# A change to a kernel

A Trainium2 kernel in raw Bass. Each change is traced through the code before it is run; then its result is given, and at the end why.

## The inputs

From the reference program:

~~~python
D_MODEL = 1024
BATCH = 1
SEQ = 2048
DEPTH = 1
ATT_HEADS = 8
ATT_KV_HEADS = 2
HEAD_DIM = 64
ATT_WIDTH = ATT_HEADS * HEAD_DIM
KV_WIDTH = ATT_KV_HEADS * HEAD_DIM
IDX_HEADS = 8
IDX_DIM = 64
TOPK_MAX = 256
Q_BLOCK = 128
ROPE_THETA = 500000.0
ROPE_FRACTION = 4
HG_HEADS = 4
HG_KDIM = 128
HG_VDIM = 128
HG_FWIDTH = HG_HEADS * HG_KDIM
HG_WIDTH = HG_HEADS * HG_VDIM
CHUNK = 64
MIX_WIDTH = ATT_WIDTH + HG_WIDTH
D_FF = ((-(-8 * D_MODEL // 3) + 255) // 256) * 256
NORM_EPS = 1e-6
IN_SPLITS = (ATT_WIDTH, KV_WIDTH, KV_WIDTH, IDX_HEADS * IDX_DIM, IDX_DIM, IDX_HEADS,
             HG_FWIDTH, HG_FWIDTH, HG_WIDTH, HG_WIDTH)
IN_WIDTH = sum(IN_SPLITS)
kernel_name = "hymba_dsa_hgrn2_sandwich_layer"
_drawn_inputs = setup_inputs
def setup_inputs(seed: int = 0) -> dict:
    key = jax.random.key(seed)
    ks = jax.random.split(key, 13)
    f32 = jnp.float32
    def w(k, shape, fan_in):
        return jax.random.normal(k, shape, f32) * (fan_in ** -0.5)
    def gain(k, shape):
        return 1.0 + 0.02 * jax.random.normal(k, shape, f32)
    return {
        "x": jax.random.normal(ks[0], (BATCH, SEQ, D_MODEL), f32),
        "norm_pre_mix": gain(ks[1], (DEPTH, D_MODEL)),
        "w_in": w(ks[2], (DEPTH, D_MODEL, IN_WIDTH), D_MODEL),
        "w_out": w(ks[3], (DEPTH, MIX_WIDTH, D_MODEL), MIX_WIDTH),
        "norm_post_mix": gain(ks[4], (DEPTH, D_MODEL)),
        "hg_lower_bound": jax.random.normal(ks[5], (DEPTH + 1, HG_FWIDTH), f32),
        "hg_out_norm": gain(ks[6], (DEPTH, HG_WIDTH)),
        "norm_pre_ffn": gain(ks[7], (DEPTH, D_MODEL)),
        "w_gate": w(ks[8], (DEPTH, D_MODEL, D_FF), D_MODEL),
        "w_up": w(ks[9], (DEPTH, D_MODEL, D_FF), D_MODEL),
        "w_down": w(ks[10], (DEPTH, D_FF, D_MODEL), D_FF),
        "norm_post_ffn": gain(ks[11], (DEPTH, D_MODEL)),
    }
def setup_inputs(seed=0):
    import zlib
    import numpy as np
    out = dict(_drawn_inputs(seed))
    spreads = {}
    factors = {'norm_post_mix': 3.496,
     'hg_out_norm': 3.459,
     'norm_pre_ffn': 3.443,
     'norm_post_ffn': 4.894}
    for name, (base, spread) in spreads.items():
        noise = np.random.default_rng([zlib.crc32(name.encode()), seed]).standard_normal(out[name].shape)
        drawn = base * np.exp(spread * noise) if base else spread * noise
        out[name] = __import__('jax').numpy.asarray(drawn.astype(out[name].dtype))
    for name, factor in factors.items():
        out[name] = (out[name] * factor).astype(out[name].dtype)
    return out
~~~

## The kernel

This version passes the check below. Parts that the changes do not touch are left out, as marked.

~~~python
from contextlib import ExitStack
import numpy as np
import concourse.bass as bass
from concourse import mybir
F32 = mybir.dt.float32
F32R = mybir.dt.float32r
BF16 = mybir.dt.bfloat16
ALU = mybir.AluOpType
ACT = mybir.ActivationFunctionType
AX_X = mybir.AxisListType.X
P = 128
T, D = 2048, 1024
NB = T // P
KD = D // P
HEADS, KV, HD = 8, 2, 64
# ... lines 16 to 19 left out
HG, HK = 4, 128
# ... lines 21 to 27 left out
IN_W = sum(SPLITS)
CHUNKS = [(HQ0 + 342 * n, 342) for n in range(5)] + [(HQ0 + 1710, 338)] + [(338 * n, 338) for n in range(4)]
NC_IN = len(CHUNKS)
NH_IN = 6
CW = 342
W_AT = [KD * sum(w for _, w in CHUNKS[:n]) for n in range(NC_IN)]
# ... lines 34 to 37 left out
LEVELS = (64, 32, 16, 8, 4, 2, 1)
NM = len(LEVELS) + 1
# ... lines 40 to 42 left out
def shape_constants():
    t = np.arange(P)
    ident = np.eye(P, dtype=np.float32)
    sums = np.zeros((P, NM + 1, P), np.float32)
    pick = np.zeros((P, NM, P), np.float32)
    u, tt = t[:, None], t[None, :]
    for n, h in enumerate(LEVELS):
        mid = (tt // (2 * h)) * 2 * h + h
        sums[:, n] = np.where(tt >= mid, (u >= mid) & (u <= tt), (u > tt) & (u < mid))
        pick[:, n] = (u // (2 * h) == tt // (2 * h)) & (u % (2 * h) < h) & (tt % (2 * h) >= h)
    sums[:, NM - 1] = u <= tt
    sums[:, NM] = u > tt
    pick[:, NM - 1] = u == tt
    causal = np.where(tt <= u, 0.0, NEG).astype(np.float32)
    half = ROPE
    inv = THETA ** (-np.arange(half, dtype=np.float32) / np.float32(half))
    ang = np.arange(T, dtype=np.float32)[:, None] * inv[None, :].astype(np.float32)
    rope = np.stack([np.cos(ang), np.sin(ang)], 1).astype(np.float32)
# ... lines 61 to 80 stand in the diff
        def psum(name, shape):
            return ctx.enter_context(nc.psum_tensor(name, shape, F32))
        def sem(name):
            return ctx.enter_context(nc.semaphore("p_" + name))
        h_hi = sb("h_hi", [P, KD, 4 * P], F32R)
        h_lo = sb("h_lo", [P, KD, 4 * P], F32R)
# ... lines 87 to 90 left out
        xt = sb("xt", [P, 3, D])
# ... lines 92 to 99 left out
        pick = sb("pick", [P, NM, P])
        lb = sb("lb", [P, 2, HG * HK])
        g_hg = sb("g_hg", [P, HG * HK])
        row = sb("row_h", [P, 2, IN_W - HQ0])
        sig = sb("sig", [P, 3, 512])
        hq = sb("hq", [P, 512])
        hk = sb("hk", [P, 512])
        gg = sb("gg", [P, 512])
        fg = sb("fg", [P, 512])
        fg_hi = sb("fg_hi", [P, 512], F32R)
        fg_lo = sb("fg_lo", [P, 512], F32R)
        khat = sb("khat", [P, 512])
        lbw = khat
        hqT = sb("hqT", [P, HG, P])
        hkT = sb("hkT", [P, HG, P])
        decay = sb("decay", [P, 2, NM, P])
# ... lines 116 to 121 stand in the diff
        osq = sb("osq", [P, HG, HK], BF16)
        hss = sb("hss", [P, HG])
        hvar = sb("hvar", [P, HG])
        hrstd = sb("hrstd", [P, HG])
        mix = sb("mix_h", [P, HG * HK])
        SA = psum("SA_p", [P, 2, 1024])
        PJ = psum("PJ", [P, 3, 512])
        SD = psum("SD", [P, 512])
        first_in, w_in, const_in = sem("first_in"), sem("w_in"), sem("const_in")
        x_in = [sem(f"x_in{n}") for n in range(3)]
        row_in = [sem("row_in0"), sem("row_in1")]
        ss_ready, rstd_ready, xn_ready = sem("ss_ready"), sem("rstd_ready"), sem("xn_ready")
        h_hi_ready = sem("h_hi_ready")
        w_hi_ready, w_lo_ready = sem("w_hi_ready"), sem("w_lo_ready")
# ... lines 136 to 147 stand in the diff
        use, reader = {}, []
        def enter(key, who):
            use[key] = len(reader)
            reader.append(who)
        def enter_turns(first, end):
            for n in range(first, end):
                if n in turned_after:
                    enter(("xT", turned_after[n]), "dve")
        enter(("xT", 0), "dve")
        enter(("xT", 1), "dve")
        enter_turns(0, begin[0])
        for b in range(NB):
            ends = [begin[b]] + [slot_end(b, k) for k in range(SLOTS)]
            for k, what in enumerate((("hqk", "tail"), ("decay0",), ("decay1",), ("level0",), ("decay2",),
                                      ("level1",), ("decay3",), ("level2",), ("level3", "kv"))):
# ... lines 163 to 165 left out
        def pair(key):
            return SA[:, use[key] % 2, :]
        def wait_pair_read(eng, n):
            done = reader[:n + 1].count(reader[n])
            eng.wait_ge(sa_free_act if reader[n] == "act" else sa_free_dve, done)
        def wait_pair_free(eng, key):
            if use[key] >= 2:
                wait_pair_read(eng, use[key] - 2)
        def wait_pair_full(eng, key):
            eng.wait_ge(sa_full, use[key] + 1)
        def linker(eng, step):
            count = [0]
            def link(ins):
                count[0] += 1
                ins.then_inc(step, 1)
                eng.wait_ge(step, count[0])
            return link
        def heads(ap, n=HG):
            return ap.rearrange("p (h t) -> p h t", h=n)
# ... lines 185 to 191 stand in the diff
        def _(sp):
# ... lines 193 to 217 stand in the diff
            load_w(0)
            load_x(1)
            load_x(2)
            sp.dma_start(am[:].rearrange("p a m t -> p (a m t)")[:, 0:(NM + 1) * P], a["c_sums"].rearrange("p m t -> p (m t)"))\
              .then_inc(const_in, 16)
            sp.dma_start(pick[:], a["c_pick"]).then_inc(const_in, 16)
            for n in range(2):
                sp.dma_start(lb[:, n, :], a["hg_lower_bound"][n:n + 1, :].broadcast_to([P, 512])).then_inc(const_in, 16)
            sp.dma_start(g_hg[:], a["hg_out_norm"].broadcast_to([P, 512])).then_inc(const_in, 16)
            load_x(3)
            load_w(1)
# ... lines 229 to 237 stand in the diff
                store(n)
            for half in stored:
                sp.wait_ge(half, 16 * NPROD // 4)
            sp.wait_ge(mix_stored, 16 * NB)
        @block.gpsimd
        def _(pool):
            g = nc.gpsimd
            link = linker(pool, pool_step)
            link(g.memset(mhalf[:], -0.5))
            def root(t):
                s = slice(t % 4, t % 4 + 1)
                pool.wait_ge(ss_ready, t + 1)
                link(g.tensor_scalar(var[:, s], ss[:, s], 1.0 / D, EPS, ALU.mult, ALU.add))
                g.tensor_tensor(rstd[:, s], var[:, s], mhalf[:, 0:1], ALU.pow).then_inc(rstd_ready, 1)
            def dense(first, end):
# ... lines 253 to 296 stand in the diff
                    pool.wait_ge(hg_half, b)
                link(g.tensor_scalar(hvar[:], hss[:], 1.0 / HK, EPS, ALU.mult, ALU.add))
# ... lines 299 to 333 stand in the diff
            def square(t):
                act.wait_ge(x_in[t % 3], 16 * (t // 3 + 1))
                if t >= 4:
                    act.wait_ge(rstd_ready, t - 3)
                if t >= 1:
                    act.wait_ge(ss_ready, t)
                s.activation(junk[:], xt[:, t % 3, :], ACT.Square, accum_out=ss[:, t % 4:t % 4 + 1]).then_inc(ss_ready, 1)
            def split_hi(t):
                wait_pair_full(act, ("xT", t))
                s.activation(h_hi[:, :, t % 4 * P:(t % 4 + 1) * P], heads(pair(("xT", t)), KD), ACT.Copy)\
# ... lines 344 to 348 left out
            def evacuate(n):
                act.wait_ge(tile_done, n + 1)
                if n % 2 == 0 and n >= 4:
                    act.wait_ge(stored[n // 2 % 2], 16 * (n // 4))
                w = width(chunk_of(n))
                s.activation(stage[:, n // 2 % 2, n % 2, 0:w], PJ[:, n % 3, 0:w], ACT.Copy).then_inc(staged, 1)
            def dense(first, end):
                for n in range(first, end):
                    if n in normed_at:
                        square(normed_at[n])
                    evacuate(n)
                    if n in turned_after:
                        split_hi(turned_after[n])
                    if n % 4 == 0 and chunk_of(n) + 1 < NPROD // 4:
                        next_hi(chunk_of(n) + 1)
            def gates(b):
                act.wait_ge(row_in[b % 2], 16 * (b // 2 + 1))
                if b >= 1:
                    act.wait_ge(gg_ready, b)
                r = row[:, b % 2, :]
                s.activation(sig[:, 0:2, :], heads(r[:, 0:1024], 2), ACT.Tanh, scale=0.5)
                s.activation(sig[:, 2, :], r[:, H_ROW["g"]:H_ROW["g"] + 512], ACT.Tanh, scale=0.5).then_inc(sig_ready, 1)
            def log_gates(b):
                act.wait_ge(hk_ready, b + 1)
                s.activation(fg[:], fg[:], ACT.Ln).then_inc(logf_ready, 1)
                act.wait_ge(logf_ready, b + 1)
                s.activation(fg_hi[:], fg[:], ACT.Copy).then_inc(fg_hi_ready, 1)
            def opening(b):
                wait_pair_full(act, ("hqk", b))
                s.activation(hqT[:], heads(pair(("hqk", b))[:, 0:512]), ACT.Copy, scale=0.5)
                s.activation(hkT[:], heads(pair(("hqk", b))[:, 512:1024]), ACT.Copy).then_inc(sa_free_act, 1)
                wait_pair_full(act, ("tail", b))
                s.activation(khat[:], pair(("tail", b))[:, 0:512], ACT.Exp).then_inc(sa_free_act, 1)
            def decays(b, h):
                n = HG * b + h
                wait_pair_full(act, (f"decay{h}", b))
                if n >= 2:
                    act.wait_ge(ke_ready, n - 1)
                    act.wait_ge(qe_ready, n - 1)
                s.activation(decay[:, h % 2], heads(pair((f"decay{h}", b)), NM), ACT.Exp).then_inc(sa_free_act, 1)
            def squares(b):
                act.wait_ge(ho_done, HG * (b + 1))
                if b >= 1:
                    act.wait_ge(hg_half, b)
                s.activation(osb[:], heads(SD[:]), ACT.Copy).then_inc(ho_out, 1)
# ... lines 394 to 397 left out
            def store_mix(b):
                act.wait_ge(hg_half, b + 1)
# ... lines 400 to 408 left out
            act.wait_ge(bounds_step, 1)
            s.activation(lb[:], lb[:], ACT.Exp).then_inc(bounds_step, 1)
            dense(6, 8)
            act.wait_ge(const_in, 5 * 16)
            s.activation(sums[:], am[:].rearrange("p a m t -> p (a m t)")[:, 0:(NM + 1) * P].rearrange("p (m t) -> p m t", t=P),
                         ACT.Copy).then_inc(sums_ready, 1)
# ... lines 415 to 440 left out
        def _(dve):
            v = nc.vector
            link = linker(dve, dve_step)
            def normalise(t):
                dve.wait_ge(rstd_ready, t + 1)
                x = xt[:, t % 3, :]
                v.scalar_tensor_tensor(x, x, rstd[:, t % 4:t % 4 + 1], gain[:], ALU.mult, ALU.mult).then_inc(xn_ready, 1)
            def split_lo(t):
                dve.wait_ge(h_hi_ready, t + 1)
                to = slice(t % 4 * P, (t % 4 + 1) * P)
                v.tensor_tensor(h_lo[:, :, to], heads(pair(("xT", t)), KD), h_hi[:, :, to].bitcast(F32), ALU.subtract)\
                 .then_inc(sa_free_dve, 1)
            def w_low(c):
                dve.wait_ge(w_hi_ready, c + 1)
                e = slice(0, KD * width(c))
                v.tensor_tensor(w_lo[:, c % 2, e], w_raw[:, e], w_hi[:, c % 2, e].bitcast(F32), ALU.subtract)\
                 .then_inc(w_lo_ready, 1)
            def dense(first, end):
                for n in range(first, end):
                    if n in normed_at:
                        normalise(normed_at[n])
                    if n in turned_after:
# ... lines 463 to 488 stand in the diff
                last.then_inc(sa_free_dve, 1)
                wait_pair_read(dve, use["kv", b])
            def hgrn_half(b):
                dve.wait_ge(hrstd_ready, b + 1)
                dve.wait_ge(gg_ready, b + 1)
                if b >= 1:
                    dve.wait_ge(mix_stored, 16 * b)
                for h in range(HG):
                    last = v.scalar_tensor_tensor(mix[:, h * HK:(h + 1) * HK], osb[:, h, :], hrstd[:, h:h + 1],
                                                  gg[:, h * HK:(h + 1) * HK], ALU.mult, ALU.mult)
                last.then_inc(hg_half, 1)
            link(v.memset(state[:], 0.0))
# ... lines 501 to 509 left out
            dve.wait_ge(const_in, 5 * 16)
            link(v.tensor_tensor(lbw[:], lb[:, 0, :], lb[:, 1, :], ALU.max))
            v.tensor_tensor(lb[:, 0, :], lb[:, 0, :], lbw[:], ALU.subtract)
            v.tensor_tensor(lb[:, 1, :], lb[:, 1, :], lbw[:], ALU.subtract).then_inc(bounds_step, 1)
            dense(5, 9)
            dve.wait_ge(bounds_step, 2)
# ... lines 516 to 541 stand in the diff
                dense(slot_end(b, 7), slot_end(b, 8))
            hgrn_half(NB - 1)
        @block.tensor
        def _(pe):
            t = nc.tensor
            def turn(i):
                pe.wait_ge(xn_ready, i + 1)
                wait_pair_free(pe, ("xT", i))
                for k in range(KD):
                    last = t.transpose(pair(("xT", i))[:, k * P:(k + 1) * P], xt[:, i % 3, k * P:(k + 1) * P], ident[:])
                last.then_inc(sa_full, 1)
# ... lines 553 to 560 stand in the diff
                    pe.wait_ge(staged, n - 2)
                tok, out = slice(i * P, (i + 1) * P), PJ[:, n % 3, 0:w]
                for k in range(KD):
                    e = slice(k * w, (k + 1) * w)
                    t.matmul(out, h_hi[:, k, tok], w_hi[:, u, e], start=(k == 0), stop=False)
                    t.matmul(out, h_hi[:, k, tok], w_lo[:, u, e], start=False, stop=False)
                    last = t.matmul(out, h_lo[:, k, tok], w_hi[:, u, e], start=False, stop=(k == KD - 1))
                last.then_inc(tile_done, 1)
            def dense(first, end):
                for n in range(first, end):
                    product(n)
                    if n in turned_after:
                        turn(turned_after[n])
            def opening(b):
                pe.wait_ge(hq_ready, b + 1)
# ... lines 576 to 580 left out
                pe.wait_ge(fg_lo_ready, b + 1)
                if b == 0:
                    pe.wait_ge(sums_ready, 1)
                wait_pair_free(pe, ("tail", b))
                t.matmul(pair(("tail", b))[:, 0:512], sums[:, NM, :], fg_hi[:], start=True, stop=False)
                t.matmul(pair(("tail", b))[:, 0:512], sums[:, NM, :], fg_lo[:], start=False, stop=True)\
                 .then_inc(sa_full, 1)
            def decays(b, h):
                key = (f"decay{h}", b)
                wait_pair_free(pe, key)
                for m in range(2):
                    for fg_part, start in ((fg_hi, True), (fg_lo, False)):
                        last = t.matmul(pair(key)[:, 512 * m:512 * (m + 1)], fg_part[:, h * HK:(h + 1) * HK],
                                        sums[:, 4 * m:4 * m + 4, :], start=start, stop=not start)
                last.then_inc(sa_full, 1)
            def levels(b, h):
                pe.wait_ge(qe_ready, HG * b + h + 1)
                pe.wait_ge(ke_ready, HG * b + h + 1)
                wait_pair_free(pe, (f"level{h}", b))
                out = heads(pair((f"level{h}", b)), NM)
# ... lines 601 to 615 stand in the diff
                wait_pair_free(pe, key)
                for h in range(HG):
                    last = t.matmul(pair(key)[:, h * HK:(h + 1) * HK], khat[:, h * HK:(h + 1) * HK], v[:, h, :],
                                    start=True, stop=True)
                last.then_inc(sa_full, 1)
# ... lines 621 to 623 left out
            dense(0, begin[0])
            for b in range(NB):
                opening(b)
                dense(begin[b], slot_end(b, 0))
                decays(b, 0)
                dense(slot_end(b, 0), slot_end(b, 1))
# ... lines 630 to 650 stand in the diff
    NCH = lambda b: -(-NK(b) // 512)
    pairs_of = lambda b: -(-NK(b) // 1024)
    asked, answered = (1, 4, 7), (2, 5, 8)
    own_halvings = (1, 1, 1, 0, 1, 1, 1, 1, 1)
    COUNTS = len(asked)
    with ExitStack() as ctx:
        def sb(name, shape, dt=F32):
            return ctx.enter_context(nc.sbuf_tensor(name, shape, dt))
        def psum(name, shape):
            return ctx.enter_context(nc.psum_tensor(name, shape, F32))
        def sem(name):
            return ctx.enter_context(nc.semaphore("m_" + name))
# ... lines 663 to 665 left out
        row = sb("row", [P, 2, HQ0])
# ... lines 667 to 702 left out
        const_in = sem("const_in")
# ... lines 704 to 711 left out
        sa_free_act, sa_free_dve = sem("sa_free_act"), sem("sa_free_dve")
# ... lines 713 to 719 left out
        stored = sem("stored")
        use, reader, sb_use, pt_order, idx_order, hi_order = {}, [], {}, {}, {}, {}
# ... lines 722 to 740 left out
        for b in range(NB):
            chunks = pairs_of(b + 1) if 2 <= b + 1 < NB else 0
# ... lines 743 to 755 left out
        def pair(key):
            return SA[:, use[key] % 2, :]
        def bank(key):
            return SBk[:, sb_use[key] % 2, :]
        def wait_pair_read(eng, n):
            done = reader[:n + 1].count(reader[n])
            eng.wait_ge(sa_free_act if reader[n] == "act" else sa_free_dve, done)
        def wait_pair_free(eng, key):
            if use[key] >= 2:
                wait_pair_read(eng, use[key] - 2)
        def wait_pair_full(eng, key):
            eng.wait_ge(sa_full, use[key] + 1)
# ... lines 768 to 770 left out
        def linker(eng, step):
            count = [0]
            def link(ins):
                count[0] += 1
                ins.then_inc(step, 1)
                eng.wait_ge(step, count[0])
            return link
        def heads(ap, n):
            return ap.rearrange("p (h t) -> p h t", h=n)
        block = ctx.enter_context(nc.Block())
        @block.sync
        def _(sp):
            sp.dma_start(ident[:], a["c_ident"]).then_inc(const_in, 16)
            for to, name in ((causal, "c_causal"), (rope, "c_rope")):
                sp.dma_start(to[:], a[name]).then_inc(const_in, 16)
            def load_att(b):
                if b >= 2:
                    wait_pair_full(sp, ("q", b - 2))
                sp.dma_start(row[:, b % 2, 0:HQ0], proj_d[b * P:(b + 1) * P, 0:HQ0]).then_inc(row_in[b % 2], 16)
            def store(b):
                sp.wait_ge(att_half, b + 1)
                sp.dma_start(mix_d[b * P:(b + 1) * P, 0:ATT], mix[:]).then_inc(stored, 16)
# ... lines 793 to 800 left out
            sp.wait_ge(stored, 16 * NB)
        @block.gpsimd
        def _(pool):
            g = nc.gpsimd
            link = linker(pool, pool_step)
            g.iota(iota8[:], [[1, 8]], base=0, channel_multiplier=0,
                   allow_small_or_imprecise_dtypes=True).then_inc(iota_ready, 1)
            pool.wait_ge(const_in, 3 * 16)
# ... lines 809 to 835 left out
        def _(act):
            s = nc.scalar
            def high(key):
# ... lines 839 to 843 left out
                else:
                    to = qT if what == "q" else qiT
# ... lines 846 to 858 left out
            def double(b):
                for key in openings(b):
                    if key[0] != "keys":
                        to = qT if key[0] == "q" else qiT
                        wait_pair_read(act, use[key])
                        s.activation(to[HD:P, 1], to[0:HD, 1].bitcast(F32), ACT.Copy).then_inc(doubled[key[0]], 1)
# ... lines 865 to 905 left out
        def _(dve):
            v = nc.vector
            link = linker(dve, dve_step)
# ... lines 909 to 914 left out
            dve.wait_ge(const_in, 3 * 16)
            dve.wait_ge(iota_ready, 1)
            def low(key):
                what, b = key
                dve.wait_ge(hi_out, hi_order[key] + 1)
                if what == "keys":
                    cols = slice(b * P, (b + 1) * P)
                    v.tensor_tensor(KT[HD:P, :, cols], heads(pair(key)[0:HD, 0:3 * P], 3),
                                    KT[0:HD, :, cols].bitcast(F32), ALU.subtract).then_inc(sa_free_dve, 1)
                else:
                    to = (qT if what == "q" else qiT)[0:HD]
# ... lines 926 to 929 left out
                    v.tensor_tensor(to[:, 1], heads(pair(key)[0:HD], 8), to[:, 0].bitcast(F32),
                                    ALU.subtract).then_inc(sa_free_dve, 1)
            def accumulate(b):
                for c in range(pairs_of(b)):
                    w = min(1024, NK(b) - 1024 * c)
                    to = score[:, 1024 * c:1024 * c + w]
                    for h in range(IH):
                        n = idx_order[b, c, h]
                        wait_pair_read(dve, use["idx", b, c, h])
# ... lines 939 to 941 left out
                        else:
                            ins = v.scalar_tensor_tensor(to, x, wi, to, ALU.mult, ALU.add)
# ... lines 944 to 951 left out
            def ask(t):
                v.tensor_scalar(mid[:], ends[:, 0:1], ends[:, 1:2], 0.5, ALU.add, ALU.mult).then_inc(mid_ready, 1)
# ... lines 954 to 963 left out
            def topk_part(t, part):
# ... lines 965 to 984 left out
                elif part == 10:
# ... lines 986 to 990 left out
                    v.tensor_scalar(left[:], cnt[:], -1.0, float(TOPK), ALU.mult, ALU.add).then_inc(left_ready, 1)
                    link(v.scalar_tensor_tensor(score[:, 0:NK(t)], above[:, 0:NK(t)], TAKEN, score[:, 0:NK(t)],
                                                ALU.mult, ALU.add))
                else:
# ... lines 995 to 1005 left out
                    v.tensor_scalar(bias[:, t % 2, 0:NK(t)], score[:, 0:NK(t)], 2.0 / 3 * TAKEN, NEG, ALU.is_gt,
                                    ALU.mult).then_inc(bias_ready, 1)
            def scores(b, h):
# ... lines 1009 to 1013 left out
                for p in range(pairs_of(b)):
                    key = ("att", b, h, p)
                    w = min(1024, NK(b) - 1024 * p)
                    cols = slice(1024 * p, 1024 * p + w)
                    wait_pair_full(dve, key)
                    v.tensor_tensor_reduce(prob[:, h % 2, cols], pair(key)[:, 0:w], bias[:, b % 2, cols], 1.0,
                                           TAKEN, ALU.add, ALU.max, mxp[:, h, p:p + 1]).then_inc(sa_free_dve, 1)
                wait_pair_read(dve, use[key])
                if pairs_of(b) == 2:
                    link(v.tensor_tensor(mxp[:, h, 0:1], mxp[:, h, 0:1], mxp[:, h, 1:2], ALU.max))
                v.tensor_scalar(nmx[:, h:h + 1], mxp[:, h, 0:1], -SM_SCALE, None, ALU.mult).then_inc(nmx_ready, 1)
            def attention_half(b):
                dve.wait_ge(pv_done, pt_order[b, HEADS - 1, NCH(b) - 1] + 1)
                if b >= 1:
                    dve.wait_ge(stored, 16 * b)
                link(v.reciprocal(rden[:], den[:]))
                v.tensor_tensor(mix[:, 0:512].rearrange("p (h d) -> p h d", d=HD),
                                SC[:].rearrange("p (h d) -> p h d", d=HD),
                                rden[:].unsqueeze(2).broadcast_to([P, HEADS, HD]), ALU.mult).then_inc(att_half, 1)
# ... lines 1033 to 1056 left out
        def _(pe):
            t = nc.tensor
            pe.wait_ge(const_in, 3 * 16)
# ... lines 1060 to 1075 left out
            def idx(b):
                wait_pair_read(pe, use["keys", b])
# ... lines 1078 to 1120 left out
            for b in range(NB):
                if 2 <= b + 1 < NB:
                    idx(b + 1)
                wait_pair_read(pe, use["keys", b])
# ... lines 1125 to 1135 left out
def out_phase(nc, a, mix_d, x1_d, h2_d):
    with ExitStack() as ctx:
        def sb(name, shape, dt=F32):
            return ctx.enter_context(nc.sbuf_tensor(name, shape, dt))
        def sem(name):
            return ctx.enter_context(nc.semaphore("o_" + name))
# ... lines 1142 to 1147 left out
        xt = sb("xt_o", [P, 2, D])
# ... lines 1149 to 1166 left out
        x_in = [sem("x_in0"), sem("x_in1")]
# ... lines 1168 to 1178 left out
        def tiles(eng, step):
# ... lines 1180 to 1190 left out
        def _(sp):
            def load_mix(i, u):
                sp.dma_start(mt[:, u, :], mix_d[bass.ds(i * P, P), :]).then_inc(mix_in[u], 16)
            def load_x(i, u):
                sp.dma_start(xt[:, u, :], a["x"][0, bass.ds(i * P, P), :]).then_inc(x_in[u], 16)
# ... lines 1196 to 1203 left out
            sp.dma_start(g_mix[:], a["norm_post_mix"].broadcast_to([P, D])).then_inc(gains_in, 16)
            sp.dma_start(g_ffn[:], a["norm_pre_ffn"].broadcast_to([P, D])).then_inc(gains_in, 16)
# ... lines 1206 to 1219 left out
        def _(pool):
# ... lines 1221 to 1223 left out
            def root(c, ready, n, done, step):
                c = slice(c, c + 1)
                wait(pool, ready, n)
                nc.gpsimd.tensor_tensor(var[:, c], ss[:, c], eps[:], ALU.add).then_inc(pool_step, 1)
# ... lines 1228 to 1236 left out
        def _(act):
# ... lines 1238 to 1252 left out
            def step(i, half, u):
                if not known(i, NB - 1):
                    turned_high(i + 1, 1 - u)
                if not known(i, 0):
                    wait(act, added, i)
                    act.dma_start(x1_d[bass.ds((i - 1) * P, P), :], xt[:, 1 - u, :]).then_inc(x1_stored[1 - u], 16)
# ... lines 1259 to 1270 left out
            act.dma_start(x1_d[(NB - 1) * P:NB * P, :], xt[:, 1, :]).then_inc(x1_stored[1], 16)
# ... lines 1272 to 1276 left out
        def _(dve):
            v = nc.vector
            def turned_low(i, u):
                wait(dve, m_hi_ready, i + 1)
                v.tensor_tensor(m_lo[:, u], pm[:], m_hi[:, u].bitcast(F32), ALU.subtract).then_inc(m_lo_ready, 1)
            def norm_x1(i, u):
                wait(dve, rstd_x1, i + 1)
                wait(dve, h_turned, i)
                v.scalar_tensor_tensor(xn[:, u, :], xt[:, u, :], rstd[:, 2 + u:3 + u], g_ffn[:], ALU.mult,
                                       ALU.mult).then_inc(xn_ready, 1)
            turned_low(0, 0)
            for k in range(KD):
                wait(dve, w_hi_ready, k + 1)
                v.tensor_tensor(w_lo[:, k, :], w_raw[:, k, :], w_hi[:, k, :].bitcast(F32),
                                ALU.subtract).then_inc(w_lo_ready, 1)
            dve.wait_ge(gains_in, 32)
            def step(i, half, u):
# ... lines 1294 to 1298 left out
                v.scalar_tensor_tensor(normed[:], po[:, u, :], rstd[:, u:u + 1], g_mix[:], ALU.mult,
                                       ALU.mult).then_inc(scaled, 1)
                wait(dve, scaled, i + 1)
                wait(dve, x_in[u], 16 * (half + 1))
                v.tensor_tensor(xt[:, u, :], xt[:, u, :], normed[:], ALU.add).then_inc(added, 1)
# ... lines 1304 to 1339 left out
def ffn_phase(nc, a, x1_d, h2_d, out):
    with ExitStack() as ctx:
        def sb(name, shape, dt=F32):
            return ctx.enter_context(nc.sbuf_tensor(name, shape, dt))
        def sem(name):
            return ctx.enter_context(nc.semaphore("f_" + name))
# ... lines 1346 to 1363 left out
        const_in = sem("const_in")
# ... lines 1365 to 1367 left out
        x_in = sem("x_in")
# ... lines 1369 to 1382 left out
        stored = sem("stored")
# ... lines 1384 to 1413 left out
        def _(sp):
            def load_unit(s, k):
                wait(sp, w_lo_ready, NU * s + k)
                kind, what = units[k]
                if kind == "up":
                    src, to = a["w_gu"][what], w_raw[:]
                else:
                    src = a["w_down"][what[0] * P:(what[-1] + 1) * P, :].rearrange("(j p) n -> p j n", p=P)
                    to = w_raw[:, 0:width(k)].rearrange("p (j n) -> p j n", n=D)
                sp.dma_start(to, src).then_inc(w_in, 16)
# ... lines 1424 to 1431 left out
            sp.dma_start(g_out[:], a["norm_post_ffn"].broadcast_to([P, D])).then_inc(const_in, 16)
            def superblock(s, more):
                for k in range(2, NU):
                    load_unit(s, k)
                    if k == NF - 2:
                        wait(sp, stored, 16 * TS * s)
                        sp.dma_start(xs[:], x1_d[bass.ds(s * SB, SB), :].rearrange("(i p) d -> p i d", p=P))\
                          .then_inc(x_in, 16)
# ... lines 1440 to 1444 left out
                for i in range(TS):
                    wait(sp, added, TS * s + i + 1)
                    sp.dma_start(out[0, bass.ds(s * SB + i * P, P), :], xs[:, i, :]).then_inc(stored, 16)
            superblocks(sp, superblock)
            wait(sp, stored, 16 * TS * NS)
        @block.gpsimd
        def _(pool):
# ... lines 1452 to 1454 left out
            def superblock(s, more):
                for i in range(TS):
                    c = slice(i, i + 1)
                    wait(pool, ss_rows, TS * s + i + 1)
                    nc.gpsimd.tensor_tensor(var[:, c], ss[:, c], eps[:], ALU.add).then_inc(pool_step, 1)
# ... lines 1460 to 1507 left out
        def _(dve):
            def split_w(s, k):
                wait(dve, w_hi_ready, NU * s + k + 1)
                w = slice(0, width(k))
                nc.vector.tensor_tensor(w_lo[:, k % 2, w], w_raw[:, w], w_hi[:, k % 2, w].bitcast(F32),
                                        ALU.subtract).then_inc(w_lo_ready, 1)
            def split_h(s, i):
                wait(dve, h_hi_ready, TS * s + i + 1)
                tok = slice(i * P, (i + 1) * P)
                nc.vector.tensor_tensor(h_lo[:, :, tok], h_source(s, i), h_hi[:, :, tok].bitcast(F32),
                                        ALU.subtract).then_inc(h_lo_ready, 1)
# ... lines 1519 to 1522 left out
            wait(dve, const_in, 16)
            def superblock(s, more):
                for f in range(NF):
                    wait(dve, silu_ready, NF * s + f + 1)
                    au = act_up[:, f % 2, :]
                    nc.vector.tensor_tensor(au, au, ps[:, 2 * (f % 4) + 1, :], ALU.mult).then_inc(hidden, 1)
# ... lines 1529 to 1626 left out
~~~

## The check

Each version is built for the chip and then run in the instruction-level simulator with its race detector on. The run must end, and the outputs must be finite and agree with the reference within bounds. A version can fail by a data race, a semaphore race, a deadlock, NaN or inf, wrong values, a read of memory that it has not written, or a refusal by the build. The simulator fills memory that was never written with NaN and refuses most reads of bytes that still belong to an earlier tile.

## Change 1, to the kernel above

~~~diff
--- before.py
+++ after.py
@@ -61,20 +61,31 @@
     rope = np.ascontiguousarray(rope.reshape(NB, P, 2, half).transpose(1, 0, 2, 3))
     return dict(c_ident=ident, c_sums=sums, c_pick=pick, c_causal=causal, c_rope=rope)
 def project_hgrn_phase(nc, a, proj_d, mix_d):
-    BL = NB // 4
-    PER = 4 * NC_IN
-    NPROD = 4 * PER
+    HG_COLS, AT_COLS = list(range(NH_IN)), list(range(NH_IN, NC_IN))
+    PASSES = [(0, HG_COLS), (0, AT_COLS), (1, HG_COLS), (1, AT_COLS), (2, HG_COLS), (3, HG_COLS),
+              (3, AT_COLS), (2, AT_COLS)]
+    chunks = [(s, col) for s, cols in PASSES for col in cols]
+    NPROD = 4 * len(chunks)
+    rows_at = {}
+    for n, (s, col) in enumerate(chunks):
+        if col == NH_IN - 1:
+            rows_at[s] = n + 1
     SLOTS = 9
-    begin = [29 + 10 * b for b in range(13)] + [149 + 11 * n // 4 for n in range(1, 4)] + [NPROD]
+    begin = [29 + 43 * b // 4 for b in range(4)] + [72 + 10 * b for b in range(4)] + [112 + 6 * b for b in range(9)]
     slot_end = lambda b, k: begin[b] + (k + 1) * (begin[b + 1] - begin[b]) // SLOTS
-    turned_after = {0: 2, 1: 3}
-    for s in range(1, BL):
-        for i in range(4):
-            turned_after[PER * s - 4 + i] = 4 * s + i
-    normed_at = {}
-    for s in range(1, BL):
-        for n, i in ((29, 0), (31, 1), (33, 2), (38, 3)):
-            normed_at[PER * (s - 1) + n] = 4 * s + i
+    tiles, turned_after, normed_at, loaded_at, uses_tile = list(range(4)), {0: 2, 1: 3}, {}, {}, {}
+    for i in range(4):
+        uses_tile[i] = i
+    for c in range(1, len(chunks)):
+        if chunks[c][0] != chunks[c - 1][0]:
+            for i, (load, norm) in enumerate(((-20, -11), (-18, -9), (-16, -7), (-4, -2))):
+                e = len(tiles)
+                tiles.append(4 * chunks[c][0] + i)
+                turned_after[4 * c - 4 + i] = e
+                normed_at[4 * c + norm] = e
+                loaded_at.setdefault(4 * c + load, []).append(e)
+                uses_tile[4 * c + i] = e
+    NT = len(tiles)
     with ExitStack() as ctx:
         def sb(name, shape, dt=F32):
             return ctx.enter_context(nc.sbuf_tensor(name, shape, dt))
@@ -116,6 +127,7 @@
         qe = sb("qe", [P, 2, NM, P])
         ke = sb("ke", [P, 2, NM - 1, P])
         am = sb("am", [P, 2, NM, P])
+        asum = sb("asum", [P, 2, P])
         elast = sb("elast", [P, HG])
         state = sb("state", [P, 2, HG, HK])
         osb = sb("osb", [P, HG, HK])
@@ -136,12 +148,13 @@
         tile_done, staged = sem("tile_done"), sem("staged")
         stored = [sem("stored0"), sem("stored1")]
         pool_step, dve_step = sem("pool_step"), sem("dve_step")
-        bounds_step, lb_ready, sums_ready = sem("bounds_step"), sem("lb_ready"), sem("sums_ready")
+        bounds_step, sums_ready = sem("bounds_step"), sem("sums_ready")
         sa_full, sa_free_act, sa_free_dve = sem("sa_full"), sem("sa_free_act"), sem("sa_free_dve")
         sig_ready, logf_ready = sem("sig_ready"), sem("logf_ready")
         hq_ready, hk_ready, gg_ready = sem("hq_ready"), sem("hk_ready"), sem("gg_ready")
         fg_hi_ready, fg_lo_ready = sem("fg_hi_ready"), sem("fg_lo_ready")
         khat_ready, qe_ready, ke_ready, am_ready = sem("khat_ready"), sem("qe_ready"), sem("ke_ready"), sem("am_ready")
+        hs_done = sem("hs_done")
         ho_done, ho_out = sem("ho_done"), sem("ho_out")
         hss_ready, hrstd_ready, hg_half = sem("hss_ready"), sem("hrstd_ready"), sem("hg_half")
         mix_stored = sem("mix_stored")
@@ -185,7 +198,7 @@
         def chunk_of(n):
             return n // 4
         def width(c):
-            return CHUNKS[c % NC_IN][1]
+            return CHUNKS[chunks[c][1]][1]
         H_ROW = dict(q=0, f=512, i=1024, g=1536)
         block = ctx.enter_context(nc.Block())
         @block.sync
@@ -193,25 +206,25 @@
             def load_x(t):
                 if t >= 3:
                     wait_pair_full(sp, ("xT", t - 3))
-                sp.dma_start(xt[:, t % 3, :], a["x"][0, t * P:(t + 1) * P, :]).then_inc(x_in[t % 3], 16)
+                sp.dma_start(xt[:, t % 3, :], a["x"][0, tiles[t] * P:(tiles[t] + 1) * P, :]).then_inc(x_in[t % 3], 16)
             def load_w(c):
                 if c >= 1:
                     sp.wait_ge(w_lo_ready, c)
-                at = W_AT[c % NC_IN]
+                at = W_AT[chunks[c][1]]
                 sp.dma_start(w_raw[:, 0:KD * width(c)], a["w_in"][:, at:at + KD * width(c)]).then_inc(w_in, 16)
             def store(n):
                 sp.wait_ge(staged, n + 2)
-                c0, w = CHUNKS[chunk_of(n) % NC_IN]
-                t = 4 * (n // PER) + n % 4
+                c0, w = CHUNKS[chunks[chunk_of(n)][1]]
+                t = 4 * chunks[chunk_of(n)][0] + n % 4
                 rows = proj_d[t * P:(t + 2) * P, c0:c0 + w].rearrange("(i p) e -> p i e", p=P)
                 sp.dma_start(rows, stage[:, n // 2 % 2, :, 0:w]).then_inc(stored[n // 2 % 2], 16)
             def load_row(b):
                 if b >= 2:
                     sp.wait_ge(ho_done, HG * (b - 1))
                     sp.wait_ge(gg_ready, b - 1)
-                sp.wait_ge(stored[b % 4 // 2], 16 * (NC_IN * (b // 4) + NH_IN))
+                sp.wait_ge(stored[b % 4 // 2], 16 * rows_at[b // 4])
                 sp.dma_start(row[:, b % 2, :], proj_d[b * P:(b + 1) * P, HQ0:IN_W]).then_inc(row_in[b % 2], 16)
-            row_before = [max(PER * (b // 4) + 24, begin[b - 1] + begin[b - 1] % 2 if b >= 2 else 0) for b in range(NB)]
+            row_before = [max(4 * rows_at[b // 4], begin[b - 1] + begin[b - 1] % 2 if b >= 2 else 0) for b in range(NB)]
             load_x(0)
             sp.dma_start(gain[:], a["norm_pre_mix"].broadcast_to([P, D])).then_inc(first_in, 16)
             sp.dma_start(ident[:], a["c_ident"]).then_inc(first_in, 16)
@@ -229,9 +242,8 @@
             for n in range(0, NPROD, 2):
                 if n % 4 == 0 and chunk_of(n) + 2 < NPROD // 4:
                     load_w(chunk_of(n) + 2)
-                for t in range(4, NB):
-                    if n == PER * (t // 4 - 1) + (10, 12, 14, 36)[t % 4]:
-                        load_x(t)
+                for e in loaded_at.get(n, []):
+                    load_x(e)
                 for b in range(NB):
                     if row_before[b] == n:
                         load_row(b)
@@ -253,44 +265,6 @@
                 for n in range(first, end):
                     if n in normed_at:
                         root(normed_at[n])
-            def gates(b):
-                r = row[:, b % 2, :]
-                pool.wait_ge(sig_ready, b + 1)
-                if b == 0:
-                    pool.wait_ge(lb_ready, 1)
-                else:
-                    wait_pair_full(pool, ("decay3", b - 1))
-                link(g.tensor_tensor(fg[:], sig[:, 1, :], lb[:, 1, :], ALU.mult))
-                g.tensor_tensor(hk[:], lb[:, 1, :], fg[:], ALU.subtract)
-                link(g.tensor_tensor(hq[:], r[:, H_ROW["q"]:H_ROW["q"] + 512], sig[:, 0, :], ALU.mult))
-                g.tensor_tensor(fg[:], lb[:, 0, :], fg[:], ALU.add).then_inc(hk_ready, 1)
-                g.tensor_tensor(hq[:], r[:, H_ROW["q"]:H_ROW["q"] + 512], hq[:], ALU.add).then_inc(hq_ready, 1)
-            def log_low(b):
-                pool.wait_ge(fg_hi_ready, b + 1)
-                g.tensor_tensor(fg_lo[:], fg[:], fg_hi[:].bitcast(F32), ALU.subtract).then_inc(fg_lo_ready, 1)
-            def tail_keys(b):
-                wait_pair_read(pool, use["tail", b])
-                g.tensor_tensor(khat[:], khat[:], hk[:], ALU.mult).then_inc(khat_ready, 1)
-            def output_gate(b):
-                z = row[:, b % 2, H_ROW["g"]:H_ROW["g"] + 512]
-                if b >= 1:
-                    pool.wait_ge(hg_half, b)
-                link(g.tensor_tensor(gg[:], z, sig[:, 2, :], ALU.mult))
-                link(g.tensor_tensor(gg[:], gg[:], z, ALU.add))
-                g.tensor_tensor(gg[:], gg[:], g_hg[:], ALU.mult).then_inc(gg_ready, 1)
-            def level_keys(b, h):
-                n = HG * b + h
-                wait_pair_read(pool, use[f"decay{h}", b])
-                if n >= 2:
-                    wait_pair_full(pool, (f"level{(n - 2) % HG}", (n - 2) // HG))
-                g.tensor_tensor(ke[:, h % 2], decay[:, h % 2, 0:NM - 1, :],
-                                hkT[:, h:h + 1, :].broadcast_to([P, NM - 1, P]), ALU.mult).then_inc(ke_ready, 1)
-            def level_sum(b, h):
-                wait_pair_read(pool, use[f"level{h}", b])
-                x = am[:, h % 2]
-                link(g.tensor_tensor(x[:, 0:4, :], x[:, 0:4, :], x[:, 4:8, :], ALU.add))
-                link(g.tensor_tensor(x[:, 0:2, :], x[:, 0:2, :], x[:, 2:4, :], ALU.add))
-                g.tensor_tensor(x[:, 0:1, :], x[:, 0:1, :], x[:, 1:2, :], ALU.add).then_inc(am_ready, 1)
             def norm(b):
                 pool.wait_ge(hss_ready, b + 1)
                 if b >= 1:
@@ -299,35 +273,13 @@
                 g.tensor_tensor(hrstd[:], hvar[:], mhalf[:], ALU.pow).then_inc(hrstd_ready, 1)
             for t in range(4):
                 root(t)
-            pool.wait_ge(const_in, 5 * 16)
-            link(g.tensor_scalar(g_hg[:], g_hg[:], 0.5, None, ALU.mult))
-            gates(0)
-            log_low(0)
+            dense(0, begin[0])
             for b in range(NB):
-                tail_keys(b)
                 dense(begin[b], slot_end(b, 0))
-                level_keys(b, 0)
-                dense(slot_end(b, 0), slot_end(b, 1))
-                level_keys(b, 1)
-                dense(slot_end(b, 1), slot_end(b, 2))
-                level_sum(b, 0)
-                output_gate(b)
-                dense(slot_end(b, 2), slot_end(b, 3))
-                level_keys(b, 2)
-                dense(slot_end(b, 3), slot_end(b, 4))
-                level_sum(b, 1)
-                dense(slot_end(b, 4), slot_end(b, 5))
-                level_keys(b, 3)
-                if b + 1 < NB:
-                    gates(b + 1)
-                dense(slot_end(b, 5), slot_end(b, 6))
-                level_sum(b, 2)
-                if b + 1 < NB:
-                    log_low(b + 1)
-                dense(slot_end(b, 6), slot_end(b, 7))
-                level_sum(b, 3)
-                dense(slot_end(b, 7), slot_end(b, 8))
-                norm(b)
+                if b >= 1:
+                    norm(b - 1)
+                dense(slot_end(b, 0), begin[b + 1])
+            norm(NB - 1)
         @block.scalar
         def _(act):
             s = nc.scalar
@@ -463,26 +415,56 @@
                         split_lo(turned_after[n])
                     if n % 4 == 0 and chunk_of(n) + 1 < NPROD // 4:
                         w_low(chunk_of(n) + 1)
-            def level_queries(b, h):
+            def gates(b):
+                r = row[:, b % 2, :]
+                dve.wait_ge(sig_ready, b + 1)
+                if b >= 1:
+                    wait_pair_full(dve, ("decay3", b - 1))
+                    dve.wait_ge(khat_ready, b)
+                link(v.tensor_tensor(fg[:], sig[:, 1, :], lb[:, 1, :], ALU.mult))
+                link(v.tensor_tensor(hk[:], lb[:, 1, :], fg[:], ALU.subtract))
+                v.tensor_tensor(fg[:], lb[:, 0, :], fg[:], ALU.add).then_inc(hk_ready, 1)
+                v.scalar_tensor_tensor(hq[:], sig[:, 0, :], 1.0, r[:, H_ROW["q"]:H_ROW["q"] + 512], ALU.add,
+                                       ALU.mult).then_inc(hq_ready, 1)
+            def log_low(b):
+                dve.wait_ge(fg_hi_ready, b + 1)
+                v.tensor_tensor(fg_lo[:], fg[:], fg_hi[:].bitcast(F32), ALU.subtract).then_inc(fg_lo_ready, 1)
+            def tail_keys(b):
+                wait_pair_read(dve, use["tail", b])
+                v.tensor_tensor(khat[:], khat[:], hk[:], ALU.mult).then_inc(khat_ready, 1)
+            def output_gate(b):
+                z = row[:, b % 2, H_ROW["g"]:H_ROW["g"] + 512]
+                if b >= 1:
+                    dve.wait_ge(hg_half, b)
+                link(v.scalar_tensor_tensor(gg[:], sig[:, 2, :], 1.0, z, ALU.add, ALU.mult))
+                v.tensor_tensor(gg[:], gg[:], g_hg[:], ALU.mult).then_inc(gg_ready, 1)
+            def level_operands(b, h):
                 n = HG * b + h
                 wait_pair_read(dve, use[f"decay{h}", b])
                 v.tensor_copy(elast[:, h:h + 1], decay[:, h % 2, NM - 1, P - 1:P])
                 if n >= 2:
-                    dve.wait_ge(ho_done, n - 1)
+                    dve.wait_ge(hs_done, n - 1)
                 v.tensor_tensor(qe[:, h % 2], decay[:, h % 2], hqT[:, h:h + 1, :].broadcast_to([P, NM, P]),
                                 ALU.mult).then_inc(qe_ready, 1)
+                v.tensor_tensor(ke[:, h % 2], decay[:, h % 2, 0:NM - 1, :],
+                                hkT[:, h:h + 1, :].broadcast_to([P, NM - 1, P]), ALU.mult).then_inc(ke_ready, 1)
             def levels(b, h):
                 n = HG * b + h
                 wait_pair_full(dve, (f"level{h}", b))
                 if n >= 2:
-                    dve.wait_ge(ho_done, n - 1)
+                    dve.wait_ge(am_ready, n - 1)
                 v.tensor_tensor(am[:, h % 2], heads(pair((f"level{h}", b)), NM), pick[:], ALU.mult)\
                  .then_inc(sa_free_dve, 1)
+                wait_pair_read(dve, use[f"level{h}", b])
+                if n >= 2:
+                    dve.wait_ge(ho_done, n - 1)
+                v.tensor_reduce(asum[:, h % 2, :], am[:, h % 2].rearrange("p m t -> p t m"), AX_X, ALU.add)\
+                 .then_inc(am_ready, 1)
             def new_state(b):
                 wait_pair_full(dve, ("kv", b))
                 dve.wait_ge(qe_ready, HG * (b + 1))
                 if b >= 1:
-                    dve.wait_ge(ho_done, HG * b)
+                    dve.wait_ge(hs_done, HG * b)
                 for h in range(HG):
                     last = v.scalar_tensor_tensor(state[:, (b + 1) % 2, h, :], state[:, b % 2, h, :], elast[:, h:h + 1],
                                                   heads(pair(("kv", b))[:, 0:512])[:, h, :], ALU.mult, ALU.add)
@@ -516,26 +498,37 @@
             link(v.tensor_tensor(lbw[:], lb[:, 0, :], lb[:, 1, :], ALU.add))
             link(v.reciprocal(lbw[:], lbw[:]))
             link(v.tensor_tensor(lb[:, 0, :], lb[:, 0, :], lbw[:], ALU.mult))
+            v.tensor_scalar(g_hg[:], g_hg[:], 0.5, None, ALU.mult)
             v.tensor_scalar(lb[:, 1, :], lb[:, 0, :], -0.5, 0.5, ALU.mult, ALU.add)
-            v.tensor_scalar(lb[:, 0, :], lb[:, 0, :], 0.5, 0.5, ALU.mult, ALU.add).then_inc(lb_ready, 1)
-            dense(9, begin[0])
+            link(v.tensor_scalar(lb[:, 0, :], lb[:, 0, :], 0.5, 0.5, ALU.mult, ALU.add))
+            dense(9, 26)
+            gates(0)
+            dense(26, 28)
+            log_low(0)
+            dense(28, begin[0])
             for b in range(NB):
+                tail_keys(b)
                 dense(begin[b], slot_end(b, 0))
-                level_queries(b, 0)
+                level_operands(b, 0)
                 dense(slot_end(b, 0), slot_end(b, 1))
-                level_queries(b, 1)
+                level_operands(b, 1)
                 if b >= 1:
                     hgrn_half(b - 1)
+                output_gate(b)
                 dense(slot_end(b, 1), slot_end(b, 2))
                 levels(b, 0)
                 dense(slot_end(b, 2), slot_end(b, 3))
-                level_queries(b, 2)
+                level_operands(b, 2)
                 dense(slot_end(b, 3), slot_end(b, 4))
                 levels(b, 1)
                 dense(slot_end(b, 4), slot_end(b, 5))
-                level_queries(b, 3)
+                level_operands(b, 3)
+                if b + 1 < NB:
+                    gates(b + 1)
                 dense(slot_end(b, 5), slot_end(b, 6))
                 levels(b, 2)
+                if b + 1 < NB:
+                    log_low(b + 1)
                 dense(slot_end(b, 6), slot_end(b, 7))
                 levels(b, 3)
                 new_state(b)
@@ -553,8 +546,8 @@
             def product(n):
                 c, i = chunk_of(n), n % 4
                 u, w = c % 2, width(c)
-                if n % PER < 4:
-                    wait_pair_read(pe, use["xT", 4 * (n // PER) + i])
+                if n in uses_tile:
+                    wait_pair_read(pe, use["xT", uses_tile[n]])
                 if i == 0:
                     pe.wait_ge(w_lo_ready, c + 1)
                 if n >= 3:
@@ -601,15 +594,16 @@
                 for m in range(NM - 1):
                     t.matmul(out[:, m, :], ke[:, h % 2, m, :], qe[:, h % 2, m, :], start=True, stop=True)
                 t.matmul(out[:, NM - 1, :], hkT[:, h, :], hqT[:, h, :], start=True, stop=True).then_inc(sa_full, 1)
-            def output(b, h):
+            def carried(b, h):
                 if h == 0 and b >= 1:
                     pe.wait_ge(ho_out, b)
                     wait_pair_read(pe, use["kv", b - 1])
-                to = heads(SD[:])[:, h, :]
-                t.matmul(to, qe[:, h % 2, NM - 1, :], state[:, b % 2, h, :], start=True, stop=False)
+                t.matmul(heads(SD[:])[:, h, :], qe[:, h % 2, NM - 1, :], state[:, b % 2, h, :], start=(h == 0), stop=False)\
+                 .then_inc(hs_done, 1)
+            def output(b, h):
                 pe.wait_ge(am_ready, HG * b + h + 1)
                 v = heads(row[:, b % 2, H_ROW["i"]:H_ROW["i"] + 512])
-                t.matmul(to, am[:, h % 2, 0, :], v[:, h, :], start=False, stop=True).then_inc(ho_done, 1)
+                t.matmul(heads(SD[:])[:, h, :], asum[:, h % 2, :], v[:, h, :], start=False, stop=(h == HG - 1)).then_inc(ho_done, 1)
             def key_values(b):
                 key, v = ("kv", b), heads(row[:, b % 2, H_ROW["i"]:H_ROW["i"] + 512])
                 pe.wait_ge(khat_ready, b + 1)
@@ -630,21 +624,25 @@
                 decays(b, 1)
                 dense(slot_end(b, 1), slot_end(b, 2))
                 levels(b, 0)
+                carried(b, 0)
                 dense(slot_end(b, 2), slot_end(b, 3))
                 decays(b, 2)
                 dense(slot_end(b, 3), slot_end(b, 4))
                 levels(b, 1)
-                output(b, 0)
+                carried(b, 1)
                 dense(slot_end(b, 4), slot_end(b, 5))
                 decays(b, 3)
+                output(b, 0)
                 dense(slot_end(b, 5), slot_end(b, 6))
                 levels(b, 2)
+                carried(b, 2)
                 output(b, 1)
                 dense(slot_end(b, 6), slot_end(b, 7))
                 levels(b, 3)
-                output(b, 2)
+                carried(b, 3)
                 key_values(b)
                 dense(slot_end(b, 7), slot_end(b, 8))
+                output(b, 2)
                 output(b, 3)
 def attention_phase(nc, a, proj_d, mix_d):
     NK = lambda b: (b + 1) * P
~~~

### Trace

1. Hunks in order.
- Constants: `PASSES`, `chunks`, `rows_at`, new `begin`, and tile tables in place of `PER` arithmetic.
- New SBUF `asum [P,2,P]`. Semaphore `lb_ready` goes and `hs_done` comes.
- `width`, `load_x`, `load_w`, `store` and `load_row` read the new tables.
- Pool loses gates, log_low, tail_keys, output_gate, level_keys and level_sum. It keeps the roots and `norm`, now in the next block.
- DVE gains those jobs, with `tensor_reduce` into `asum`. It also halves `g_hg`.
- PE `product` uses `uses_tile`. `output` is split into `carried` (state term, `hs_done`) and `output` (`asum` term, `ho_done`), both on SD.

2. Tables. The passes hold 6+4+6+4+6+6+4+4 = 40 chunks, so NPROD = 160. `begin` is 29,39,50,61,72,82,92,102,112,118,...,160: 17 entries, the last equal to NPROD. Each (s, col) pair appears once. `rows_at` = {0:6, 1:16, 2:26, 3:32}. Each chunk stores once on each half, so `16 * rows_at[b // 4]` counts exactly the stores up to that set's last HG chunk. That wait is complete only when all of them have landed.

3. Tile events. s changes at c = 10, 20, 26 and 36, giving e = 4..19. For c=10: loads at 20,22,24,36; norms at 29,31,33,38; turns after 36..39; uses at 40..43. For c=36: loads 124,126,128,140; norms 133,135,137,142; turns 140..143; uses 144..147. Does h_hi slot i get overwritten early? `turned_after[4*c-4+i]` follows product 4c-4+i, the last reader of token slot i, and matmuls complete in program order. `load_x(7)` waits for xT 4, turned after product 36. SP has issued stores through 34 by then, and evacuate(36) needs only stores through 32, so product 36 can run. `load_x(19)` at 140 waits for xT 16 in the same way. Tile e=16 carries `tiles[16]` = 8, which matches chunk s=2.

4. Rows. `row_before`: b=0,1 at 24; b=2 at 40; b=3 at 50; b=4 at 64; b=8 at 104; b=12 at 130; b=15 at 148. `load_row(5)` at n=72 waits for `ho_done` 16, block 3's last output. PE issues that before product 72, and evacuations 72 and 74 need only stores already issued, so no cycle. For b=4, load at 64 needs evacuation 63; slot_end(3,2)=64, and DVE reaches `gates(4)` later, at slot_end(3,4)=67. ACT's main loop is left out, so its exact place for gates is unseen. Overwriting row b-2: outputs and key_values are covered by `ho_done`, the g columns by `gg_ready`, and the q columns by `hq_ready` through PE's opening.

5. DVE gates. The fg product is linked, hk is linked, then fg is finished with `hk_ready`. Could fg_hi or fg_lo still be in use? `wait_pair_full(dve, ("decay3", b - 1))` comes after PE's last read of both. hk's readers are PE's transposes, earlier on PE, and tail_keys, covered by `khat_ready` >= b. hq is read only by those transposes. sig[0:2] is rewritten by ACT after `gg_ready`, whose DVE instruction follows the gates of that block. The (sig+1)*q form equals the old q*sig+q. `gg` likewise matches, and its overwrite waits for `hg_half` b, incremented just above.

6. Start-up. `pool.wait_ge(const_in, ...)` is gone with its users; DVE already waits `const_in` 80 before touching lb. The g_hg halving is followed by a linked instruction and by many before output_gate(0). lb[:,0] is linked before gates(0). `lbw` aliases khat: ACT's first khat write needs PE's tail, which needs `fg_lo_ready`, after DVE's last lbw use.

7. `qe` and `ke`. Operands n=2 wait `hs_done` 1: carried(0,0), which PE issues behind levels(0,0), so both the ke and qe readers are finished. n=7 waits 6. hkT and hqT are rewritten after hqk(b+1), behind PE levels that waited for `qe_ready` and `ke_ready`. decay slots wait for both semaphores; elast precedes qe on DVE and new_state waits for `qe_ready`. PE's last read of state[(b+1)%2] was in carried(b-1,3), `hs_done` 4b, which is the wait used for it; DVE's own read in new_state(b-1) is behind the `wait_pair_read` that ends new_state.

8. `am` and `asum`. levels n writes am, waits on its own `sa_free_dve`, then reduces [P,128,8] over m into [P,128]: the same sum as the old tree, all fp32, one VectorE input in SBUF. `asum[n%2]` waits `ho_done` n-1, i.e. output(n-2). Rewriting am waits `am_ready` n-1, the reduce of n-2. The old staging of c_sums in am ends at `sums_ready`, which PE waits for before tail(0).

9. Does SD keep its partial sums? SD is one 2 KiB bank. carried(b,0) has start=True and clears the bank's bits, as the Trainium skill's PSUM page describes for `first_mm`. carried(b,1), start=False, finds clear bits and overwrites. output(b,0) adds on columns 0-127, whose bits are set. carried(b,2) follows and still finds clear bits on 256-383; output(b,1), carried(b,3), output(b,2) and output(b,3) add or overwrite correctly. No second start occurs until block b+1, which waits `ho_out` b+1. Had each head used start=True, carried(b,1) would have cleared head 0's bits before output(b,0). ACT reads SD only after `ho_done` 4(b+1), and no carried runs then, so there is no collision.

10. Deadlock on PE and DVE, block b. PE: levels0, carried0, decays2, levels1, carried1, decays3, output0, levels2, carried2, output1, levels3, carried3, kv, output2, output3. DVE levels2 needs `ho_done` 4b+1 (output0), whose input is levels0's reduce; levels3 needs output1, which needs levels1; operands3 needs carried1. new_state needs kv, ahead of output2. All waits point backwards. The pair order of PE is unchanged and matches the enter order.

11. carried(b,0) now waits for ACT's squares(b-1) at slot 2, earlier than before. In the old code PE levels(b,0) at that same slot needed `ke_ready` from Pool, which came after `norm(b-1)`, hence after squares(b-1). So the unchanged ACT order already supplied it there. log_low on DVE waits `fg_hi_ready` at slot 6, after gates at slot 5; ACT's log_gates call is unseen. Pool `norm(b-1)` sits before root 19 (n=142, block 13), and DVE's normalise waits on it. The chain runs through squares(12) and `ho_done` 52, issued before opening(13); only an ACT call later than split_hi at 143 would close a cycle.

12. Space. Printed and inferable buffers come to 207,648 bytes with `asum` (h 32,768, w_raw/hi/lo 54,720, row 16,384 and the rest). A junk buffer of 2,048 or 4,096 bytes plus some hundred bytes of statistics gives at most about 212,000, against about 212,800. Junk's dtype is in left-out lines; both cases fit.

13. Short blocks. For b>=8, 6 products over 9 slots give ends 0,1,2,2,3,4,4,5,6; empty dense ranges are harmless. norm(15) follows Pool's loop, and hgrn_half(15) follows output_gate(15), so both final counts are reached.

14. Weighing. No fault was found. The riskiest access is the open accumulation across four heads in SD, closed by `start=(h == 0)` with the `ho_out` wait. Remaining risk is ACT's unseen call order beside a busier DVE, and the tight SBUF total. The forecast is that this version passes.

Verdict before the run: it passes the check (chance of passing: 83 in 100).

### Result

The version passed the check. It also gave the right result on a Trainium2 chip.

## Why change 1 passed

A near version failed with a data race:

~~~text
RaceCondition: Single-core race (core 0)
WRITE(gg) without proper synchronization with prior op READ(gg) which is DVE instruction #83, but this WRITE is only synchronized with DVE instructions through #75.
Prior Instruction I-1934 : DVE TensorScalarPtr wait:S[p_gg_ready]>=1 out=[dt.float32@mix_h_set:[[512, 128], [1, 128]]] in=[dt.float32@osb_set:[[512, 128], [1, 128]], dt.float32@hrstd_set:[[4, 128], [1, 1]], dt.float32@gg_set:[[512, 128], [1, 128]]] op0=AluOpType.mult reverse0=False op1=AluOpType.mult reverse1=False apply_transpose=False is_tensor_scalar_addr=False is_scalar_tensor_tensor=True is_tensor_tensor_scan=False negate_second_output=False 
[cut]
~~~

From that version to this one:

~~~diff
--- before.py
+++ after.py
@@ -421,6 +421,7 @@
                 if b >= 1:
                     wait_pair_full(dve, ("decay3", b - 1))
+                    dve.wait_ge(khat_ready, b)
                 link(v.tensor_tensor(fg[:], sig[:, 1, :], lb[:, 1, :], ALU.mult))
-                v.tensor_tensor(hk[:], lb[:, 1, :], fg[:], ALU.subtract)
+                link(v.tensor_tensor(hk[:], lb[:, 1, :], fg[:], ALU.subtract))
                 v.tensor_tensor(fg[:], lb[:, 0, :], fg[:], ALU.add).then_inc(hk_ready, 1)
                 v.scalar_tensor_tensor(hq[:], sig[:, 0, :], 1.0, r[:, H_ROW["q"]:H_ROW["q"] + 512], ALU.add,
@@ -434,4 +435,6 @@
             def output_gate(b):
                 z = row[:, b % 2, H_ROW["g"]:H_ROW["g"] + 512]
+                if b >= 1:
+                    dve.wait_ge(hg_half, b)
                 link(v.scalar_tensor_tensor(gg[:], sig[:, 2, :], 1.0, z, ALU.add, ALU.mult))
                 v.tensor_tensor(gg[:], gg[:], g_hg[:], ALU.mult).then_inc(gg_ready, 1)
@@ -449,4 +452,6 @@
                 n = HG * b + h
                 wait_pair_full(dve, (f"level{h}", b))
+                if n >= 2:
+                    dve.wait_ge(am_ready, n - 1)
                 v.tensor_tensor(am[:, h % 2], heads(pair((f"level{h}", b)), NM), pick[:], ALU.mult)\
                  .then_inc(sa_free_dve, 1)
~~~

Moving `output_gate` from Pool to DVE puts its overwrite of `gg` on the same engine as its last reader, so queue order looks sufficient. In block b, `hgrn_half(b - 1)` reads `gg` four times and is followed at once by `output_gate(b)`, which rewrites it.

The line that orders the two is `dve.wait_ge(hg_half, b)`, met by `last.then_inc(hg_half, 1)` on the fourth read. The kernel before the change had it as `pool.wait_ge(hg_half, b)`.

The near version dropped it, and its message names that pair: a `WRITE(gg)` known to follow DVE instructions only through #75, against a read in #83 whose output is `mix_h_set` and whose inputs include `osb_set`, `hrstd_set` and `gg_set`. The wait `S[p_gg_ready]>=1` points to `hgrn_half(0)`, so the write is likely the first one in `output_gate(1)`.

The deciding rule comes from the message: the detector can refuse an overwrite behind a read for want of a semaphore even on one engine. It does not do so for every such pair: at start-up the last write of `lb[:, 0, :]` follows the read of it for `lb[:, 1, :]` with no semaphore between them, and this version passes. The Vector page measures only same-engine read-after-write as stale, and does not say that an overwrite behind a read is harmful. The near version on a chip: not run.

The shared SD bank is kept right by `start=(h == 0)`, following the PSUM page's rule that `first_mm` clears the bank's bits.

The trace in hindsight. The forecast was right. Step 5 decided it: the `gg` overwrite "waits for `hg_half` b, incremented just above". Steps 7 to 10 close the ring reuse and the SD accumulation, and their numbers recount.

Step 4 is false in "slot_end(3,2)=64, and DVE reaches `gates(4)` later, at slot_end(3,4)=67". The gates call follows `dense(slot_end(b, 4), slot_end(b, 5))`, so it comes after slot_end(3,5) = 68. The conclusion stands.

Steps 4 and 11 left ACT's unprinted call order open, and step 12's SBUF total rested partly on unprinted buffers. The result settles the deadlock and space doubts.

To carry over. When a job moves onto the engine that also reads its output buffer, check that the wait guarding the overwrite moves with it: the race detector can ask for a semaphore between that read and the write even on one queue.
